# A change to a kernel

A Trainium2 kernel in Tile. Each change is traced through the code before it is run; then its result is given, and at the end why.

## The inputs

From the reference program:

~~~python
D_MODEL = 2048
BATCH = 1
SEQ = 256
DEPTH = 1
N_MEM = 256
MIX_W = D_MODEL // 2
GLA_HEADS = 4
GLA_DV = MIX_W // GLA_HEADS
GLA_DK = GLA_DV // 2
GLA_RANK = 16
GLA_TAU = 16.0
GLA_CHUNK = 64
SB_HEADS = 8
SB_DH = MIX_W // SB_HEADS
SB_BLOCK = 128
MEM_HEADS = 4
MEM_DH = MIX_W // MEM_HEADS
N_BRANCH = 3
D_FF = int(math.ceil(8 * D_MODEL / 3 / 256) * 256)
EPS = 1e-6
SPLIT_SIZES = [
    GLA_HEADS * GLA_DK,
    GLA_HEADS * GLA_DK,
    GLA_HEADS * GLA_DV,
    GLA_HEADS * GLA_DV,
    GLA_RANK,
    SB_HEADS * SB_DH,
    SB_HEADS * SB_DH,
    SB_HEADS * SB_DH,
    MEM_HEADS * MEM_DH,
    N_BRANCH * D_MODEL,
]
IN_W = int(sum(SPLIT_SIZES))
SPLIT_POINTS = [int(p) for p in np.cumsum(SPLIT_SIZES)[:-1]]
kernel_name = "hybrid_gla_stickbreaking_memxattn_gated"
_drawn_inputs = setup_inputs
def setup_inputs(seed: int = 0) -> dict:
    key = jax.random.key(seed)
    ks = jax.random.split(key, 24)
    L, D = DEPTH, D_MODEL
    def w(k, shape, fan_in):
        return jax.random.normal(k, shape, jnp.float32) * (fan_in ** -0.5)
    def gain(k, shape):
        return 1.0 + 0.02 * jax.random.normal(k, shape, jnp.float32)
    return {
        "x": jax.random.normal(ks[0], (BATCH, SEQ, D), jnp.float32),
        "mem": jax.random.normal(ks[1], (BATCH, N_MEM, D), jnp.float32),
        "attn_norm": gain(ks[2], (L, D)),
        "w_in": w(ks[3], (L, D, IN_W), D),
        "gla_w_a2": w(ks[4], (L, GLA_RANK, GLA_HEADS * GLA_DK), GLA_RANK),
        "gla_b_a": 0.1 * jax.random.normal(ks[5], (L, GLA_HEADS * GLA_DK), jnp.float32),
        "gla_out_norm": gain(ks[6], (L, GLA_DV)),
        "w_br_gla": w(ks[7], (L, GLA_HEADS * GLA_DV, D), GLA_HEADS * GLA_DV),
        "sb_q_norm": gain(ks[8], (L, SB_DH)),
        "sb_k_norm": gain(ks[9], (L, SB_DH)),
        "w_br_sb": w(ks[10], (L, SB_HEADS * SB_DH, D), SB_HEADS * SB_DH),
        "mem_norm": gain(ks[11], (L, D)),
        "w_mem_kv": w(ks[12], (L, D, 2 * MEM_HEADS * MEM_DH), D),
        "mem_q_norm": gain(ks[13], (L, MEM_DH)),
        "mem_k_norm": gain(ks[14], (L, MEM_DH)),
        "w_br_mem": w(ks[15], (L, MEM_HEADS * MEM_DH, D), MEM_HEADS * MEM_DH),
        "w_o": w(ks[16], (L, D, D), D),
        "ffn_norm": gain(ks[17], (L, D)),
        "w_gate_up": w(ks[18], (L, D, 2 * D_FF), D),
        "w_down": w(ks[19], (L, D_FF, D), D_FF),
    }
def setup_inputs(seed=0):
    import zlib
    import numpy as np
    out = dict(_drawn_inputs(seed))
    spreads = {}
    factors = {'attn_norm': 3.408,
     'gla_b_a': 4.056,
     'gla_out_norm': 8.0,
     'sb_q_norm': 29.378,
     'sb_k_norm': 25.3,
     'mem_norm': 8.0,
     'mem_q_norm': 8.0,
     'mem_k_norm': 8.0,
     'ffn_norm': 12.112}
    for name, (base, spread) in spreads.items():
        noise = np.random.default_rng([zlib.crc32(name.encode()), seed]).standard_normal(out[name].shape)
        drawn = base * np.exp(spread * noise) if base else spread * noise
        out[name] = __import__('jax').numpy.asarray(drawn.astype(out[name].dtype))
    for name, factor in factors.items():
        out[name] = (out[name] * factor).astype(out[name].dtype)
    return out
~~~

## The kernel

This version passes the check below.

~~~python
from contextlib import ExitStack
import numpy as np
import concourse.bass as bass
import concourse.tile as tile
from concourse import mybir
from concourse._compat import with_exitstack
F32 = mybir.dt.float32
F32R = mybir.dt.float32r
I32 = mybir.dt.int32
AF = mybir.ActivationFunctionType
ALU = mybir.AluOpType
AX = mybir.AxisListType
P = 128
T = 256
D = 2048
KD = D // P
NB = 512
KG = 4
MIX = 1024
GH, GDK, GDV, GR, GC = 4, 128, 256, 16, 64
SH, SD = 8, 128
MH, MD = 4, 256
FF = 5632
EPS = 1e-6
TAU = 16.0
SP = KG
PAD = 96
A_GA = 3072
O_GQ, O_GK, O_GV, O_GR, O_SQ = 0, 512, 1024, 2048, 3072
O_SK, O_SV, O_MQ, O_G = O_SQ + MIX, O_SQ + 2 * MIX, O_SQ + 3 * MIX, O_SQ + 4 * MIX
VECS = {
    "mem_norm": 16,
    "attn_norm": 16,
    "ffn_norm": 16,
    "mem_k_norm": 2,
    "mem_q_norm": 2,
    "gla_out_norm": 2,
    "sb_q_norm": 1,
    "sb_k_norm": 1,
}
C_ID, C_STRICT, C_CAUSAL = 0, P, 2 * P
C_R = 3 * P
R_LATER, R_ONES, R_TRI, R_REST, R_IND = (P * i for i in range(5))
R_W = R_IND + 2
C_W = C_R + R_W
def constants():
    i, j = np.arange(P)[:, None], np.arange(P)[None, :]
    same = (i // GC) == (j // GC)
    blocks = [
        i == j,
        i < j,
        i <= j,
        i > j,
        np.ones((P, P), bool),
        (i <= j) & same,
        i > j,
        (i // GC) == np.arange(P // GC)[None, :],
    ]
    scale = [1, 1, 1, 1, 1, 1 / TAU, 1 / TAU, 1 / TAU]
    return np.concatenate([b.astype(np.float32) * np.float32(s) for b, s in zip(blocks, scale)], 1)
@with_exitstack
def trunk(ctx: ExitStack, tc: tile.TileContext, a, out):
    nc = tc.nc
    PS = bass.MemoryType.PSUM
    dve, act, pe = nc.vector, nc.scalar, nc.tensor
    const = ctx.enter_context(tc.tile_pool(name="const", bufs=1))
    IT = 2 * NB
    dram = ctx.enter_context(tc.tile_pool(name="dram", bufs=1, space=bass.MemoryType.DRAM))
    free_raw, splits, turn = [], [], [0]
    def widen(name, raw, w, side="right"):
        pool = tc.alloc_tile_pool(name=name, bufs=1, side=side, reuse_waits="tile")
        free_raw.extend([(pool, raw, "raw")] * raw)
        splits.extend([(pool, w)] * w)
        return pool
    def give_up(pool):
        for x in (free_raw, splits):
            x[:] = [y for y in x if y[0] is not pool]
    def narrow(pool):
        give_up(pool)
        pool.release()
    pad = tc.alloc_tile_pool(name="pad", bufs=1, side="right")
    pad.tile([P, PAD], F32, name="pad")
    ring1 = widen("ring1", 3, 4)
    gog = tc.alloc_tile_pool(name="gog", bufs=2, side="right")
    small = ctx.enter_context(tc.tile_pool(name="small", bufs=2))
    main = ctx.enter_context(tc.tile_pool(name="main", bufs=1))
    xpool = ctx.enter_context(tc.tile_pool(name="xpool", bufs=1))
    fpool = ctx.enter_context(tc.tile_pool(name="fpool", bufs=1))
    ps = ctx.enter_context(tc.tile_pool(name="ps", bufs=4, space=PS))
    def acc():
        return ps.tile([P, NB], F32, tag="acc", name="acc", bufs=4)
    def tmp():
        return ps.tile([P, NB], F32, tag="tmp", name="tmp", bufs=4)
    background, making = [], set()
    def step():
        while background:
            try:
                return next(background[0])
            except StopIteration:
                background.pop(0)
    def flush():
        while background:
            step()
    def pipelined(stages, n, gap, pause=False):
        for r in range(n + gap * (len(stages) - 1)):
            for i in reversed(range(len(stages))):
                j = r - gap * i
                if 0 <= j < n:
                    stages[i](j)
                    yield
            if pause:
                yield
    def split(hi, lo, src, scale=None):
        if scale is None:
            act.copy(hi, src)
            dve.tensor_tensor(lo, src, hi.bitcast(F32), op=ALU.subtract)
        else:
            act.activation(hi, src, AF.Copy, scale=scale)
            dve.scalar_tensor_tensor(lo, src, scale, hi.bitcast(F32), op0=ALU.mult, op1=ALU.subtract)
    def rsqrt_mean(ss, n, width):
        m = small.tile([P, width], F32, name="rs_m", bufs=4)
        dve.tensor_scalar(m[:], ss, 1.0 / n, EPS, op0=ALU.mult, op1=ALU.add)
        h = small.tile([P, width], I32, name="rs_h", bufs=4)
        dve.tensor_scalar(h[:], m[:].bitcast(I32), 1, None, op0=ALU.logical_shift_right)
        yi = small.tile([P, width], I32, name="rs_i", bufs=4)
        dve.tensor_scalar(yi[:], h[:], float(0x5F3759DF), -1.0, op0=ALU.subtract, op1=ALU.mult)
        y = yi[:].bitcast(F32)
        for k in range(4):
            t = small.tile([P, width], F32, name="rs_t", bufs=4)
            dve.scalar_tensor_tensor(t[:], y, -0.5, y, op0=ALU.mult, op1=ALU.mult)
            dve.tensor_tensor(t[:], t[:], m[:], op=ALU.mult)
            yn = small.tile([P, width], F32, name=f"rs_y{k}", bufs=4)
            dve.scalar_tensor_tensor(yn[:], t[:], 1.5, y, op0=ALU.add, op1=ALU.mult)
            y = yn[:]
        return y
    def loads():
        slot = pool, bufs, tag = free_raw.pop(0)
        return pool.tile([P, KG, NB], F32, tag=tag, name="raw", bufs=bufs), lambda: free_raw.append(slot)
    def parts():
        turn[0] += 1
        pool, n = splits[turn[0] % len(splits)]
        return [pool.tile([P, IT], F32R, tag=f"w{x}", name=f"w{x}", bufs=n) for x in "hl"]
    kit, halves = None, []
    def piece():
        if kit is not None:
            return kit.tile([P, NB], F32, tag="cv", name="cv", bufs=8)
        if not halves:
            two = gog.tile([P, 2, NB], F32, name="two", tag="g_og")
            halves.extend([two[:, 1], two[:, 0]])
        return halves.pop()
    def gemm(xs, w, c0, row0=0, first=(), load=nc.sync.dma_start, fine=False):
        o = [acc() for _ in range(2)]
        nk = len(xs)
        sizes = list(first)
        sizes += [min(KG, nk - k) for k in range(sum(sizes), nk, KG)]
        k0 = 0
        for n in sizes:
            xp = [x() if callable(x) else x for x in xs[k0 : k0 + n]]
            raw, done = loads()
            r0 = row0 + k0
            load(raw[:, :n], w[c0 // NB, :, r0 : r0 + n])
            for g in range(0, n, 2):
                m = min(2, n - g)
                wh, wl = (x[:].rearrange("p (k n) -> p k n", k=2) for x in parts())
                split(wh[:, :m], wl[:, :m], raw[:, g : g + m])
                if g + m == n:
                    done()
                for t in range(2):
                    s = slice(t * P, (t + 1) * P)
                    for j in range(m):
                        xh, xl = xp[g + j]
                        k = k0 + g + j
                        pe.matmul(o[t][:], xh[:, s], wh[:, j], start=k == 0, stop=False)
                        pe.matmul(o[t][:], xh[:, s], wl[:, j], start=False, stop=False)
                        pe.matmul(o[t][:], xl[:, s], wh[:, j], start=False, stop=k == nk - 1)
                    if fine and t == 0:
                        step()
                step()
            k0 += n
        return o
    def sgemm(xs, forms, w, blks, p, row0=0, late=False, moved=True, base=None, end=False):
        nk = len(xs)
        o = {(t, j): acc() for t in range(2) for j in range(2)}
        x0, x1 = tmp(), tmp()
        c, q, loaded, begun = {}, {}, {}, set()
        def load(j, k):
            raw, done = loads()
            n = min(KG, nk - k)
            nc.sync.dma_start(raw[:, :n], w[blks[j], :, row0 + k : row0 + k + n])
            return raw, done
        def mm(dst, xp, wh, wl, last):
            xh, xl = xp
            pe.matmul(dst[:], xh, wh, start=id(dst) not in begun, stop=False, skip_group_check=True)
            begun.add(id(dst))
            pe.matmul(dst[:], xh, wl, start=False, stop=False, skip_group_check=True)
            pe.matmul(dst[:], xl, wh, start=False, stop=last, skip_group_check=True)
        def half(raw, g):
            wh, wl = (x[:].rearrange("p (k n) -> p k n", k=2) for x in parts())
            split(wh, wl, raw[:, g : g + 2])
            return wh, wl
        def prod(dst, left, b, last, *sums):
            for g in range(0, p, 2):
                for to, of in sums:
                    x, y = (q[i][0][:, g : g + 2] for i in (to, of))
                    dve.tensor_tensor(x, x, y, op=ALU.add)
                wh, wl = half(q[b][0], g)
                for i in range(2):
                    mm(dst, left[g + i], wh[:, i], wl[:, i], last and g + i == p - 1)
                step()
        def single(h, t):
            return [[x[:, t * P : (t + 1) * P] for x in xs[h * SP + i]] for i in range(SP)]
        def formed(f):
            return [[x[:, f, i] for x in forms] for i in range(SP)]
        def made():
            while id(forms) in making:
                step()
        def put(at, *src):
            if base and at[0]:
                v = base(at[1])
                dve.tensor_tensor(v, v, src[0][:], op=ALU.add)
                if len(src) > 1:
                    dve.tensor_tensor(v, v, src[1][:], op=ALU.subtract)
                return
            if late or at[0]:
                c[at] = piece()
                dst = c[at][:]
            else:
                dst = o[at][:]
                begun.add(id(o[at]))
            if len(src) == 1:
                act.copy(dst, src[0][:])
            else:
                dve.tensor_tensor(dst, src[0][:], src[1][:], op=ALU.subtract)
        def fetch(i, j, k):
            q[i] = load(j, k)
            loaded.update({(j, k + g): (q[i][0], g, None) for g in range(p, SP, 2)})
        def p1():
            fetch(21, 0, SP)
            prod(x0, single(1, 0), 21, False)
            put((0, 0), x0)
        def p2(last):
            fetch(11, 0, 0)
            prod(o[0, 0], single(0, 0), 11, last)
            if moved and not late:
                nc.gpsimd.dma_start(q[11][0][:, :p], q[21][0][:, :p], accum_op=ALU.add)
        def p3(last):
            if 12 not in q:
                fetch(12, 1, 0)
            prod(o[0, 1], formed(0), 12, last)
        def q4(last):
            prod(o[1, 0], single(0, 1), 11, last, *([] if moved and not late else [(11, 21)]))
        def p5():
            fetch(22, 1, SP)
            prod(x1, formed(1), 21, True, (21, 22))
            c["p5"] = piece()
            act.copy(c["p5"][:], x1[:])
        def p6():
            if 12 not in q:
                fetch(12, 1, 0)
            nc.gpsimd.dma_start(q[22][0][:, :p], q[12][0][:, :p], accum_op=ALU.add)
            prod(x0, formed(2), 21, False, (21, 12))
            put((0, 1), c["p5"], x0)
        def p7():
            prod(x0, formed(3), 22, True)
            put((1, 0), x0)
            put((1, 1), c["p5"], x0)
        def rest(j, k, last):
            if (j, k) not in loaded:
                raw, done = load(j, k)
                loaded.update({(j, k + g): (raw, g, done if g or k + 2 == nk else None) for g in (0, 2)})
            raw, g, done = loaded[j, k]
            wh, wl = half(raw, g)
            if done:
                done()
            for t in range(2):
                for i in range(2):
                    xp = [x[:, t * P : (t + 1) * P] for x in xs[k + i]]
                    mm(o[t, j], xp, wh[:, i], wl[:, i], (t, j) in last and i == 1)
            step()
        r0, r1 = ([(rest, j, k) for k in range(2 * SP, nk, 2)] for j in range(2))
        l21, l22, l11, l12 = (
            [(rest, j, k + g) for g in range(p, SP, 2)] for j, k in ((0, SP), (1, SP), (0, 0), (1, 0))
        )
        a, b, e, f, g, h, i = ((x,) for x in (p1, p2, p3, q4, p5, p6, p7))
        if late:
            seq = [a, *l21, b, *l11, *r0, *r1[:1], (made,), g, *l22, *r1[1:2], h, e, *l12, *r1[2:3], i, f, *r1[3:]]
        elif end:
            seq = [a, *l21, *r0, g, h, *l22, b, *l11, e, *l12, i, f, *r1]
        else:
            seq = [a, *l21, *r0[:2], g, *r0[2:], h, *l22, b, *l11, e, *l12, *r1[:2], i, *r1[2:3], f, *r1[3:]]
        uses = {21: [a, g, h, f, *l21], 22: [g, h, i, *l22], 11: [b, f, *l11], 12: [h, e, *l12]}
        into = {p2: [(0, 0)], p3: [(0, 1)], q4: [(1, 0)]}
        todo = [into.get(x[0], [(t, x[1]) for t in range(2)] if len(x) > 1 else []) for x in seq]
        gone = []
        for n, (what, *args) in enumerate(seq):
            left = {at for later in todo[n + 1 :] for at in later}
            last = [at for at in todo[n] if at not in left]
            what(*args, *([last] if args else [bool(last)] if what in into else []))
            for x, by in uses.items():
                if (what, *args) in by and not any(y in by for y in seq[n + 1 :]):
                    q[x][1]()
            for j in range(2):
                if j not in gone and (p7,) not in seq[n + 1 :] and not {(0, j), (1, j)} & left:
                    gone.append(j)
                    def result(t, j=j):
                        if (t, j) in c:
                            dve.tensor_tensor(c[t, j][:], o[t, j][:], c[t, j][:], op=ALU.add)
                            return c[t, j][:]
                        return o[t, j][:]
                    yield j, result
    def form_tiles():
        return [fpool.tile([P, 4, SP, P], F32R, name=f"s{x}", tag=f"s{x}") for x in "hl"]
    def make_forms(parts, place):
        def add(dst, a, b, op=ALU.add):
            dve.tensor_tensor(dst, a, b, op=op)
        def make():
            a = {}
            for k in range(2):
                for i in range(2):
                    at = piece()
                    a[i, k] = at[:].rearrange("p (k t) -> p k t", k=SP)
                    n = 0
                    for h, l in parts:
                        m = h.shape[1]
                        lo, hi = max(k * SP, n), min((k + 1) * SP, n + m)
                        if lo < hi:
                            add(
                                a[i, k][:, lo - k * SP : hi - k * SP],
                                *(x[:, lo - n : hi - n, i * P : (i + 1) * P].bitcast(F32) for x in (h, l)),
                            )
                        n += m
                    yield
            a11, a12, a21, a22 = a[0, 0], a[0, 1], a[1, 0], a[1, 1]
            for f, dst, x, y, op in (
                (1, a21, a22, a21, ALU.subtract),
                (3, a22, a12, a22, ALU.subtract),
                (2, a12, a21, a12, ALU.subtract),
                (0, a11, a11, a12, ALU.add),
            ):
                add(dst, x, y, op)
                yield
                split(place[0][:, f], place[1][:, f], dst)
                yield
            making.remove(id(place))
        making.add(id(place))
        background.append(make())
        return place
    def transpose(dst, src):
        pe.transpose(dst, src, ident)
    def load_T(tiles, src, gain, stage):
        have, at = set(), []
        for h, l in tiles:
            at += [(h[:, k], l[:, k]) for k in range(h.shape[1])]
        def chunk(k):
            if k not in have:
                g, G = (k, 1) if k < 2 else (k // 2 * 2, 2)
                have.update(range(g, g + G))
                r = stage.tile([P, 2, T], F32, name="xraw", tag="xraw", bufs=6)
                (nc.scalar if g == 0 and src is a["memT"] else nc.sync).dma_start(
                    r[:, :G], src[g * P : (g + G) * P, :].rearrange("(g p) t -> p g t", p=P)
                )
                if g == 0 and src is a["memT"]:
                    first()
                for j in range(G):
                    split(*at[g + j], r[:, j], gain[:, g + j : g + j + 1])
            return at[k]
        return [lambda k=k: chunk(k) for k in range(KD)]
    def token_rstd(name, src, r, n):
        ss = const.tile([P, 2], F32, name=f"{name}_ss")
        for t in range(2):
            raw, done = loads()
            x = raw[:].rearrange("p g n -> p (g n)")
            nc.sync.dma_start(x, src[t * P : (t + 1) * P, :])
            act.activation(x, x, AF.Square, accum_out=ss[:, t : t + 1])
            done()
            yield
        y = rsqrt_mean(ss[:], D, 2)
        dve.tensor_copy(r[:], y)
        dve.tensor_scalar(n[:], y, -1.0, None, op0=ALU.mult)
    def evac(dst, o, rstd):
        for t in range(2):
            act.activation(dst[:, t], o[t][:], AF.Copy, scale=rstd[:, t : t + 1])
    def project(dst, xs, w, c0, rstd):
        for n in range(0, MIX, NB):
            evac(dst[:, :, n : n + NB], gemm(xs, w, c0 + n), rstd)
    def normed_T(dst, src, heads, dim, gain, scratch, wait=0):
        for _ in range(wait):
            yield
        ss = small.tile([P, 2, heads], F32, name="hn_ss")
        for t in range(2):
            for n in range(0, MIX, NB):
                sq = scratch()
                act.activation(sq[:], src[:, t, n : n + NB], AF.Square)
                dve.tensor_reduce(
                    ss[:, t, n // dim : (n + NB) // dim],
                    sq[:].rearrange("p (h d) -> p h d", d=dim),
                    axis=AX.X,
                    op=ALU.add,
                )
            yield
        y = rsqrt_mean(ss[:].rearrange("p t h -> p (t h)"), dim, 2 * heads)
        for t in range(2):
            v = src[:, t].rearrange("p (h d) -> p h d", h=heads)
            dve.tensor_tensor(
                v, v, y[:, t * heads : (t + 1) * heads].unsqueeze(2).to_broadcast([P, heads, dim]), op=ALU.mult
            )
            yield
        yield
        e = dim // P
        for c in range(0, 8, 2 * e):
            for q in range(e):
                p = tmp()
                for i in range(2):
                    ch = c + q + i * e
                    for t in range(2):
                        transpose(p[:, i * T + t * P : i * T + (t + 1) * P], src[:, t, ch * P : (ch + 1) * P])
                d = dst[:, c + q : c + q + e + 1 : e, :]
                act.activation(d, p[:].rearrange("p (c t) -> p c t", c=2), AF.Copy, scale=gain[:, q : q + 1])
                yield
    w_in, w_kv = a["w_in"], a["w_mem_kv"]
    vecs = const.tile([P, sum(VECS.values())], F32, name="vecs")
    def first():
        nc.scalar.dma_start(vecs[:], a["vecs"])
        act.preload_act_table_set("natural_log_exp_and_others")
    gain, i = {}, 0
    for n, cols in VECS.items():
        gain[n] = vecs[:, i : i + cols]
        i += cols
    g_mem, g_attn, g_ffn = gain["mem_norm"], gain["attn_norm"], gain["ffn_norm"]
    g_mk, g_mq, g_sk = gain["mem_k_norm"], gain["mem_q_norm"], gain["sb_k_norm"]
    g_gla = gain["gla_out_norm"]
    opool = tc.alloc_tile_pool(name="mems", bufs=2, side="right", reuse_waits="tile")
    sec = tc.alloc_tile_pool(name="sec", bufs=1)
    def section(name, tag):
        return sec.tile([P, 2, MIX], F32, tag=tag, name=name)
    def pair(name):
        t = main.tile([P, 2, 2, MIX], F32, tag="resid", name=name)
        return t[:, 0], t[:, 1]
    def chunks(t):
        return t.rearrange("p a b -> p (a b)").rearrange("p (c t) -> p c t", c=8)
    free_raw.extend([(fpool, 1, "sh"), (fpool, 1, "sl"), (sec, 1, "d")])
    mk, mkT = section("mk", "a"), chunks(section("mkT", "b")[:])
    mv, mqT = pair("mv_mqT")
    mqT = chunks(mqT)
    mempool = tc.alloc_tile_pool(name="mempool", bufs=2)
    zeros = mempool.tile([P, NB], mybir.dt.bfloat16, name="zeros", bufs=1)
    dve.memset(zeros[:], 0.0)
    idle = tmp()
    for _ in range(10):
        pe.matmul(idle[:], zeros[:, :P], zeros[:], start=True, stop=True)
    def outT():
        return [opool.tile([P, 8, T], F32R, tag="o", name=f"o{x}", bufs=4) for x in "hl"]
    mems = load_T([outT(), outT()], a["memT"], g_mem, mempool)
    cst = const.tile([P, C_R], F32, name="cst")
    cr = const.tile([P, R_W], F32R, name="cr")
    r_mem, nr_mem, r_x, nr_x = (const.tile([P, 2], F32, name=n) for n in ("r_mem", "nr_mem", "r_x", "nr_x"))
    def load_consts():
        raw, done = loads()
        r = raw[:].rearrange("p g n -> p (g n)")
        nc.sync.dma_start(r[:, :C_W], a["consts"])
        act.copy(cst[:], r[:, :C_R])
        act.copy(cr[:], r[:, C_R:C_W])
        done()
        yield
    o = gemm(mems, w_kv, 0, first=(1, 1, 2, 2, 2))
    ident = cst[:, C_ID : C_ID + P]
    strict = cst[:, C_STRICT : C_STRICT + P]
    causal = cst[:, C_CAUSAL : C_CAUSAL + P]
    xtiles = [xpool.tile([P, KD, T], F32R, name=f"xT{x}", tag=f"xT{x}") for x in "hl"]
    xs = load_T([xtiles], a["xT"], g_attn, mempool)
    ind = cr[:, R_IND : R_IND + 2]
    later, ones, tri, rest = (cr[:, i : i + P] for i in (R_LATER, R_ONES, R_TRI, R_REST))
    g_sqs = const.tile([P, 1], F32, name="g_sqs")
    dve.tensor_scalar(g_sqs[:], gain["sb_q_norm"], SD**-0.5, None, op0=ALU.mult)
    background += [token_rstd("mem", a["mem"], r_mem, nr_mem), load_consts()]
    o1 = gemm(mems, w_kv, NB)
    flush()
    evac(mk[:, :, :NB], o, r_mem)
    evac(mk[:, :, NB:], o1, r_mem)
    def load_x():
        for k in range(0, KD, 2):
            xs[k]()
            yield
    background.append(normed_T(mkT, mk, MH, MD, g_mk, lambda: mempool.tile([P, NB], F32, name="hn_sq", tag="hn")))
    background.append(load_x())
    background.append(token_rstd("x", a["x"], r_x, nr_x))
    project(mv, mems, w_kv, MIX, r_mem)
    flush()
    xs = [x() for x in xs]
    give_up(fpool)
    give_up(sec)
    mempool.release()
    att = tc.alloc_tile_pool(name="att", bufs=2)
    pre = widen("pre", 1, 0, "left")
    opool.release()
    def ring(tag, bufs, dtype=F32):
        return att.tile([P, NB], dtype, tag=tag, name=tag, bufs=bufs)
    def ra():
        return ring("ra", 4)
    def rb():
        return ring("rb", 2)
    def rc():
        return ring("rc", 2, F32R)
    def rd():
        return ring("rd", 2, F32R)
    def outside(name):
        return dram.tile([P, 8, T], F32, name=name)
    def put_out(o, c, src):
        for i in range(src.shape[1] // T):
            v = att.tile([P, T], F32, name="out", tag="out", bufs=2)
            act.copy(v[:], src[:, i * T : (i + 1) * T])
            nc.scalar.dma_start(o[:, c + i], v[:])
    def fetch_out(o, place):
        high, low = place
        def work():
            raw, done = loads()
            v = raw[:].rearrange("p g n -> p (g n)").rearrange("p (c t) -> p c t", c=8)
            nc.sync.dma_start(v, o[:])
            yield
            for c in range(0, 8, 4):
                split(high[:, c : c + 4], low[:, c : c + 4], v[:, c : c + 4])
                if c == 4:
                    done()
                yield
        background.append(work())
        return high, low
    od_mem, od_sb = outside("od_mem"), outside("od_sb")
    m_pr, m_prT = {}, {}
    def m_scores(h):
        s = tmp()
        sv = s[:].rearrange("p (t m) -> p t m", t=2)
        for t in range(2):
            for e in range(2):
                c = 2 * h + e
                pe.matmul(sv[:, t], mqT[:, c, t * P : (t + 1) * P], mkT[:, c, :], start=e == 0, stop=e == 1)
        mx = small.tile([P, 2], F32, name="mx")
        dve.tensor_reduce(mx[:], sv, axis=AX.X, op=ALU.max)
        dve.tensor_scalar(mx[:], mx[:], -(MD**-0.5), None, op0=ALU.mult)
        m_pr[h] = pr = ra()[:].rearrange("p (a b) -> p a b", a=2)
        sm = small.tile([P, 2], F32, name="sm")
        for t in range(2):
            act.activation(
                pr[:, t], sv[:, t], AF.Exp, bias=mx[:, t : t + 1], scale=MD**-0.5, accum_out=sm[:, t : t + 1]
            )
        dve.reciprocal(sm[:], sm[:])
        for t in range(2):
            dve.tensor_scalar(pr[:, t], pr[:, t], sm[:, t : t + 1], None, op0=ALU.mult)
    def m_turn(h):
        pr = m_pr.pop(h)
        pt = tmp()
        for m in range(2):
            for t in range(2):
                transpose(pt[:, m * T + t * P : m * T + (t + 1) * P], pr[:, t, m * P : (m + 1) * P])
        m_prT[h] = prT = rb()[:].rearrange("p (a b) -> p a b", a=2)
        act.copy(prT.rearrange("p m t -> p (m t)"), pt[:])
    def m_out(h):
        prT = m_prT.pop(h)
        o = tmp()
        for e in range(2):
            for m in range(2):
                pe.matmul(
                    o[:, e * T : (e + 1) * T],
                    mv[:, m, h * MD + e * P : h * MD + (e + 1) * P],
                    prT[:, m],
                    start=m == 0,
                    stop=m == 1,
                )
        put_out(od_mem, 2 * h, o[:])
    def wide(dst, c0, p=SP):
        for j, result in sgemm(xs, sx, w_in, (c0 // NB, c0 // NB + 1), p):
            for t in range(2):
                v = dst[:, t, j * NB : (j + 1) * NB]
                act.activation(v, result(t), AF.Copy, scale=r_x[:, t : t + 1])
    sx = make_forms([xtiles], form_tiles())
    mq = section("mq", "d")
    evac(mq[:, :, :NB], gemm(xs, w_in, O_MQ), r_x)
    ring_a = widen("ring_a", 2, 2)
    evac(mq[:, :, NB:], gemm(xs, w_in, O_MQ + NB), r_x)
    flush()
    background.append(normed_T(mqT, mq, MH, MD, g_mq, ra, 3))
    background.append(pipelined((m_scores, m_turn, m_out), MH, 1))
    sq = section("sq", "a")
    wide(sq, O_SQ)
    sqT = []
    def q_T():
        sqT.append(chunks(section("sqT", "b")[:]))
        yield from normed_T(sqT[0], sq, SH, SD, g_sqs, ra, 3)
    background.append(q_T())
    sk = section("sk", "d")
    wide(sk, O_SK)
    flush()
    sqT = sqT[0]
    skT_sv = main.tile([P, 2, 2, MIX], F32, tag="resid", name="skT_sv")
    skT, sv_ = chunks(skT_sv[:, 0]), skT_sv[:, 1]
    background.append(normed_T(skT, sk, SH, SD, g_sk, ra, 3))
    wide(sv_, O_SV)
    def sigmoid(dst, o, t, table):
        if table:
            act.activation(dst, o, AF.Sigmoid, scale=r_x[:, t : t + 1])
        else:
            act.activation(dst, o, AF.Exp, scale=nr_x[:, t : t + 1])
            dve.tensor_scalar(dst, dst, 3e38, None, op0=ALU.min)
            act.activation(dst, dst, AF.Ln, bias=1.0)
            act.activation(dst, dst, AF.Exp, scale=-1.0)
    W = 3 * P
    def diagonal(x):
        return x[:, :W].rearrange("p (b q) -> p b q", b=3)[:, 0:3:2, :]
    strict2 = strict.unsqueeze(1).to_broadcast([P, 2, P])
    s_l, s_n = {}, {}
    def s_scores(h):
        z = tmp()
        pe.matmul(z[:, 0:T], skT[:, h, 0:P], sqT[:, h, :], start=True, stop=True)
        pe.matmul(z[:, T:W], skT[:, h, P:T], sqT[:, h, P:T], start=True, stop=True)
        s_l[h] = ls = ra()
        act.activation(ls[:, :W], z[:, :W], AF.Abs)
        act.activation(ls[:, :W], ls[:, :W], AF.Exp, scale=-1.0)
        act.activation(ls[:, :W], ls[:, :W], AF.Ln, bias=1.0)
        nl = rb()
        dve.scalar_tensor_tensor(nl[:, :W], z[:, :W], 0.0, ls[:, :W], op0=ALU.max, op1=ALU.add)
        dve.scalar_tensor_tensor(ls[:, :W], z[:, :W], 0.0, ls[:, :W], op0=ALU.min, op1=ALU.subtract)
        dve.tensor_tensor(diagonal(nl), diagonal(nl), strict2, op=ALU.mult)
        s_n[h] = nh, nlo = rc(), rd()
        split(nh[:, :W], nlo[:, :W], nl[:, :W])
    def s_rest(h):
        ls = s_l[h]
        r = tmp()
        for i, n in enumerate(s_n.pop(h)):
            pe.matmul(r[:, :W], later, n[:, :W], start=i == 0, stop=False)
            pe.matmul(r[:, P:T], ones, n[:, T:W], start=False, stop=i == 1)
        dve.tensor_tensor(ls[:, :W], ls[:, :W], r[:, :W], op=ALU.subtract)
        act.activation(ls[:, :W], ls[:, :W], AF.Exp)
        dve.tensor_tensor(diagonal(ls), diagonal(ls), strict2, op=ALU.mult)
    def s_out(h):
        ls = s_l.pop(h)
        o = tmp()
        pe.matmul(o[:, 0:T], sv_[:, 0, h * SD : (h + 1) * SD], ls[:, 0:T], start=True, stop=False)
        pe.matmul(o[:, P:T], sv_[:, 1, h * SD : (h + 1) * SD], ls[:, T:W], start=False, stop=True)
        put_out(od_sb, h, o[:, :T])
    flush()
    background.append(pipelined((s_scores, s_rest, s_out), SH, 1, True))
    gqk, gv = section("gqk", "a"), section("gv", "d")
    wide(gqk, O_GQ)
    wide(gv, O_GV)
    flush()
    sqT = None
    gr = section("gr", "b")
    for j, result in sgemm(xs, sx, w_in, (O_GR // NB, O_GR // NB + 1), SP):
        for t in range(2):
            sg, o = ra()[:], result(t)
            sigmoid(sg, o, t, False)
            v = gr[:, t, j * NB : (j + 1) * NB]
            act.activation(v, o, AF.Copy, scale=r_x[:, t : t + 1])
            dve.tensor_tensor(v, v, sg, op=ALU.mult)
    narrow(ring_a)
    opool = tc.alloc_tile_pool(name="opool", bufs=4, side="right", reuse_waits="tile")
    narrow(pre)
    gl = tc.alloc_tile_pool(name="gl", bufs=1, reuse_waits="tile")
    def pause(n):
        for _ in range(n):
            yield
    S = [gl.tile([P, GDV], F32, name=f"S{h}", bufs=1) for h in range(GH)]
    o_gla, g_og = [], []
    causal4 = causal.bitcast(I32).unsqueeze(1).to_broadcast([P, GH, P])
    def gla():
        for t in range(2):
            ls, e = ra(), rb()
            for i in range(2):
                nc.scalar.dma_start(e[i * GR : (i + 1) * GR], a["gla_w_a2"])
            nc.scalar.dma_start(ls[:], a["gla_b_a"])
            yield
            u = tmp()
            pe.matmul(u[:], gaT[:, t * P : (t + 1) * P], e[: 2 * GR], start=True, stop=True)
            dve.scalar_tensor_tensor(ls[:], u[:], r_x[:, t : t + 1], ls[:], op0=ALU.mult, op1=ALU.add)
            e = rb()
            act.activation(e[:], ls[:], AF.Abs)
            act.activation(e[:], e[:], AF.Exp, scale=-1.0)
            act.activation(e[:], e[:], AF.Ln, bias=1.0)
            dve.scalar_tensor_tensor(ls[:], ls[:], 0.0, e[:], op0=ALU.min, op1=ALU.subtract)
            lh, ll = rc(), rd()
            split(lh[:], ll[:], ls[:])
            yield from pause(4)
            sums = [(tri, tmp())] + ([(rest, tmp())] if t == 0 else [])
            dc = tmp()
            for w, dst in sums:
                pe.matmul(dst[:], w, lh[:], start=True, stop=False)
                pe.matmul(dst[:], w, ll[:], start=False, stop=True)
            for h in range(GH):
                for i, l in enumerate((lh, ll)):
                    pe.matmul(
                        dc[:, 2 * h : 2 * h + 2], l[:, h * GDK : (h + 1) * GDK], ind, start=i == 0, stop=i == 1
                    )
            b = sums[0][1]
            qe, ke = ra(), ra()
            act.activation(qe[:], b[:], AF.Exp)
            act.activation(ke[:], b[:], AF.Exp, scale=-1.0)
            dec = small.tile([P, 2 * GH], F32, name="g_dec")
            act.activation(dec[:], dc[:, : 2 * GH], AF.Exp)
            dve.scalar_tensor_tensor(qe[:], gqk[:, t, :512], GDK**-0.5, qe[:], op0=ALU.mult, op1=ALU.mult)
            dve.tensor_tensor(ke[:], gqk[:, t, 512:], ke[:], op=ALU.mult)
            if t == 0:
                kd = ra()
                act.activation(kd[:], sums[1][1][:], AF.Exp)
                dve.tensor_tensor(kd[:], gqk[:, t, 512:], kd[:], op=ALU.mult)
            yield from pause(3)
            def turned(src):
                p = tmp()
                for h in range(GH):
                    transpose(p[:, h * P : (h + 1) * P], src[:, h * GDK : (h + 1) * GDK])
                return p[:].rearrange("p (h t) -> p h t", h=GH)
            p = turned(qe)
            qT = ra()[:].rearrange("p (h t) -> p h t", h=GH)
            q2 = rb()[:, :T].rearrange("p (h t) -> p h t", h=GH)
            act.copy(qT[:, :, :GC], p[:, :, :GC])
            first_64 = dec[:].rearrange("p (h c) -> p h c", h=GH)[:, :, :1].to_broadcast([P, GH, GC])
            dve.tensor_tensor(qT[:, :, GC:], p[:, :, GC:], first_64, op=ALU.mult)
            act.copy(q2, p[:, :, GC:])
            yield from pause(2)
            p = turned(ke)
            keT = rb()[:].rearrange("p (h t) -> p h t", h=GH)
            dve.tensor_copy(keT, p)
            yield from pause(3)
            p, p2 = tmp(), tmp()
            for h in range(GH):
                pe.matmul(p[:, h * P : (h + 1) * P], keT[:, h], qT[:, h], start=True, stop=True)
            for h in range(GH):
                pe.matmul(p2[:, h * GC : (h + 1) * GC], keT[:, h], q2[:, h], start=True, stop=True)
            sT = ra()[:].rearrange("p (h t) -> p h t", h=GH)
            nc.gpsimd.memset(sT, 0.0)
            dve.copy_predicated(sT[:GC], causal4[:GC], p[:].rearrange("p (h t) -> p h t", h=GH)[:GC])
            dve.copy_predicated(
                sT[GC:, :, GC:], causal4[GC:, :, GC:], p2[:, :T].rearrange("p (h t) -> p h t", h=GH)[GC:]
            )
            yield from pause(3)
            og = gog.tile([P, GH, GDV], F32, name="g_og", tag="g_og")
            ss = small.tile([P, GH], F32, name="g_ss")
            vh = [gv[:, t, h * GDV : (h + 1) * GDV] for h in range(GH)]
            def pairs_of(into):
                return [into[h // 2][:, h % 2 * GDV : (h % 2 + 1) * GDV] for h in range(GH)]
            ov = pairs_of([tmp(), tmp()])
            for h in range(GH):
                pe.matmul(ov[h], sT[:, h], vh[h], start=h % 2 == 0, stop=t == 0, skip_group_check=True)
                if t == 1:
                    pe.matmul(ov[h], qT[:, h], S[h][:], start=False, stop=True, skip_group_check=True)
            if t == 0:
                d = pairs_of([tmp(), tmp()])
                for h in range(GH):
                    pe.matmul(d[h], kd[:, h * GDK : (h + 1) * GDK], vh[h], start=True, stop=True)
                    act.copy(S[h][:], d[h])
            yield from pause(3)
            for h in range(GH):
                act.activation(og[:, h], ov[h], AF.Square, accum_out=ss[:, h : h + 1])
                dve.tensor_copy(og[:, h], ov[h])
            y = rsqrt_mean(ss[:], GDV, GH)
            yield
            dve.tensor_tensor(og[:], og[:], y.unsqueeze(2).to_broadcast([P, GH, GDV]), op=ALU.mult)
            yield
            ogf = og[:].rearrange("p h d -> p (h d)")
            dve.tensor_tensor(ogf, ogf, gr[:, t], op=ALU.mult)
            yield
            g_og.append(ogf)
    def gla_T():
        o_gla.extend(outT())
        for t, ogf in enumerate(g_og):
            for c in range(0, 8, 4):
                for e_ in range(2):
                    p = tmp()
                    for q in range(2):
                        ch = c + e_ + 2 * q
                        transpose(p[:, q * P : (q + 1) * P], ogf[:, ch * P : (ch + 1) * P])
                    split(
                        *(x[:, c + e_ : c + e_ + 3 : 2, t * P : (t + 1) * P] for x in o_gla),
                        p[:, :T].rearrange("p (c t) -> p c t", c=2),
                        g_gla[:, e_ : e_ + 1],
                    )
                    yield
    steps = gla()
    next(steps)
    at_sb, at_mem = outT(), outT()
    o_mem = fetch_out(od_mem, at_mem)
    raw, done = loads()
    raw = raw[:].rearrange("p g n -> p (g n)")[:, : KD * GR].rearrange("p (k n) -> p k n", k=KD)
    nc.sync.dma_start(raw, a["w_ga"])
    p = tmp()
    w_ga = parts()[0][:, : KD * 2 * GR].rearrange("p (k n) -> p k n", k=KD)
    split(w_ga[:, :, :GR], w_ga[:, :, GR:], raw)
    done()
    for k, x in enumerate(xs):
        for i in range(2):
            pe.matmul(p[: 2 * GR, :T], w_ga[:, k], x[i], start=k + i == 0, stop=(k, i) == (KD - 1, 1))
        if k % 8 == 7:
            step()
    gaT = gl.tile([2 * GR, T], F32, name="gaT", bufs=1)
    dve.tensor_copy(gaT[:], p[: 2 * GR, :T])
    flush()
    background.append(steps)
    def to_chunks(src, n, hi, lo, gain):
        yield
        for c in range(0, 4, 2):
            p = tmp()
            for q in range(2):
                for t in range(2):
                    i = n + (c + q) * P
                    transpose(p[:, q * T + t * P : q * T + (t + 1) * P], src[t][:, i : i + P])
            if gain is None:
                split(*(x[:, c : c + 2].rearrange("p c t -> p (c t)") for x in (hi, lo)), p[:])
            else:
                for q in range(2):
                    i = n // P + c + q
                    split(hi[:, c + q], lo[:, c + q], p[:, q * T : (q + 1) * T], gain[:, i : i + 1])
            yield
    def pairs(t):
        return [(t[0][:, k], t[1][:, k]) for k in range(8)]
    merged = main.tile([P, 2, D], F32, name="merged", tag="resid")
    ysd = dram.tile([P, 2, D], F32, name="ysd")
    for n in range(0, D, NB):
        o = gemm(pairs(o_mem), a["w_br_mem"], n, fine=True)
        for t in range(2):
            act.copy(merged[:, t, n : n + NB], o[t][:])
        if n == NB:
            rest_of = background[:]
            background.clear()
            o_sb = fetch_out(od_sb, at_sb)
            background.extend(rest_of)
    for n in range(0, D, NB):
        if n + NB == D:
            flush()
            gl.release()
            att.release()
            sec.release()
            ring2 = widen("ring2", 3, 1, "left")
            kit = mrg = tc.alloc_tile_pool(name="mrg", bufs=1, reuse_waits="tile")
        o = gemm(pairs(o_sb), a["w_br_sb"], n, fine=True)
        for t in range(2):
            y = gl.tile([P, NB], F32, name="y", tag="y", bufs=2) if kit is None else piece()
            act.copy(y[:], o[t][:])
            nc.gpsimd.dma_start(ysd[:, t, n : n + NB], y[:])
    def merge(m, g, y):
        yield
        if y is None:
            dve.tensor_tensor(m, m, g, op=ALU.mult)
        else:
            dve.tensor_tensor(g, y, g, op=ALU.mult)
            dve.tensor_tensor(m, m, g, op=ALU.add)
    background.append(gla_T())
    tm, later_on = [], []
    for b in (2, 1, 0):
        if b == 0:
            flush()
            xo = pairs(o_gla)
        for n0 in range(0, D, 2 * NB):
            yr = []
            if b == 1:
                for n in (n0, n0 + NB):
                    yr.append(gog.tile([P, 2, NB], F32, name="yr", tag="g_og"))
                    nc.sync.dma_start(yr[-1][:], ysd[:, :, n : n + NB])
            gs = []
            k = (b * D + n0) // NB
            for j, result in sgemm(xs, sx, a["w_gate"], (k, k + 1), 4):
                gs.append([piece()[:] for t in range(2)])
                for t in range(2):
                    g = gs[-1][t]
                    act.activation(g, result(t), AF.Sigmoid, scale=r_x[:, t : t + 1])
                    m = merged[:, t, n0 + j * NB : n0 + (j + 1) * NB]
                    if b:
                        background.append(merge(m, g, yr[j][:, t] if b == 1 else None))
            if b:
                continue
            if n0 > 0:
                sm_ = make_forms(tm[:1], form_tiles())
            for n, g in zip((n0, n0 + NB), gs):
                y = gemm(xo, a["w_br_gla"], n)
                for t in range(2):
                    m = merged[:, t, n : n + NB]
                    dve.tensor_tensor(g[t], y[t][:], g[t], op=ALU.mult)
                    dve.tensor_tensor(m, m, g[t], op=ALU.add)
                if n == n0:
                    tm.append(outT())
                part = [x[:, n // NB % 2 * 4 : n // NB % 2 * 4 + 4] for x in tm[-1]]
                (background if len(tm) == 1 else later_on).append(
                    to_chunks([merged[:, t] for t in range(2)], n, *part, None)
                )
    background[:0] = later_on
    ms = pairs(tm[0]) + pairs(tm[1])
    hh = xpool.tile([P, KD, T], F32R, name="hh", tag="xTh")
    hl = xpool.tile([P, KD, T], F32R, name="hl", tag="xTl")
    x2 = None
    x2d = dram.tile([P, 2, D], F32, name="x2d")
    ss = small.tile([P, 2, 4], F32, name="x2_ss", bufs=1)
    for n0 in range(0, D, 2 * NB):
        xr = []
        for n in (n0, n0 + NB):
            xr.append(gog.tile([P, 2, NB], F32, name="xr", tag="g_og"))
            nc.sync.dma_start(xr[-1][:], a["x"][:, n : n + NB].rearrange("(t p) n -> p t n", p=P))
        for j, result in sgemm(ms, sm_, a["w_o"], (n0 // NB, n0 // NB + 1), SP, late=n0 == 0):
            if x2 is None:
                x2 = main.tile([P, 2, D], F32, name="x2", tag="resid")
            n = n0 + j * NB
            for t in range(2):
                v = x2[:, t, n : n + NB]
                dve.tensor_tensor(v, result(t), xr[j][:, t], op=ALU.add)
                act.activation(xr[j][:, t], v, AF.Square, accum_out=ss[:, t, n // NB : n // NB + 1])
                nc.gpsimd.dma_start(x2d[:, t, n : n + NB], v)
            k = n // P
            background.append(
                to_chunks([x2[:, t] for t in range(2)], n, hh[:, k : k + 4], hl[:, k : k + 4], g_ffn)
            )
    hs = [(hh[:, k], hl[:, k]) for k in range(KD)]
    s2 = small.tile([P, 2], F32, name="s2")
    dve.tensor_reduce(s2[:], ss[:], axis=AX.X, op=ALU.add)
    r2 = const.tile([P, 2], F32, name="r2")
    dve.tensor_copy(r2[:], rsqrt_mean(s2[:], D, 2))
    mrg.release()
    opool.release()
    gog.release()
    ring3 = widen("ring3", 0, 1)
    kit = ffn = tc.alloc_tile_pool(name="ffn", bufs=1, reuse_waits="tile")
    sf = make_forms([(hh, hl)], form_tiles())
    NF = FF // NB
    for part in (range(0, 4), range(4, 8), range(8, NF)):
        fs, tiles = [], []
        for i in part:
            for j, result in sgemm(hs, sf, a["w_gate_up"], (i, NF + i), 4 if i else 2, late=i == 0):
                if j == 0:
                    g = [piece()[:] for t in range(2)]
                    for t in range(2):
                        act.activation(g[t], result(t), AF.Silu, scale=r2[:, t : t + 1])
                    continue
                u = [piece()[:] for t in range(2)]
                for t in range(2):
                    dve.scalar_tensor_tensor(u[t], result(t), r2[:, t : t + 1], g[t], op0=ALU.mult, op1=ALU.mult)
            f = [kit.tile([P, 4, T], F32R, name=f"f{x}", bufs=4) for x in "hl"]
            background.append(to_chunks(u, 0, *f, None))
            tiles.append(f)
            fs += [(f[0][:, k], f[1][:, k]) for k in range(4)]
            if len(tiles) == 2:
                sd = main.tile([P, 2, 4, SP, P], F32R, name="sd", tag="resid")
                sd = make_forms(tiles, [sd[:, 0], sd[:, 1]])
        final = part[-1] == NF - 1
        if final:
            x2s = [fpool.tile([P, D], F32, tag=f"s{x}", name="x2s") for x in "hl"]
            for t in range(2):
                nc.gpsimd.dma_start(x2s[t][:], x2d[:, t])
        for n0 in range(0, D, 2 * NB):
            blks = (n0 // NB, n0 // NB + 1)
            end = final and n0 + 2 * NB == D
            base = (lambda j: x2s[1][:, n0 + j * NB : n0 + (j + 1) * NB]) if final else None
            for j, result in sgemm(
                fs, sd, a["w_down"], blks, 2 if end else SP, row0=4 * part[0], moved=end, base=base, end=end
            ):
                n = n0 + j * NB
                for t in range(2):
                    if not final:
                        v = piece()
                        act.copy(v[:], result(t))
                        nc.gpsimd.dma_start(x2d[:, t, n : n + NB], v[:], accum_op=ALU.add)
                        continue
                    width = NB // 2 if n + NB == D else NB
                    for c in range(0, NB, width):
                        v = x2s[t][:, n + c : n + c + width]
                        dve.tensor_tensor(v, v, result(t)[:, c : c + width], op=ALU.add)
                        q = nc.scalar if (t, n + c + width) == (1, D) else nc.sync
                        q.dma_start(out[t * P : (t + 1) * P, n + c : n + c + width], v)
    for pool in (ffn, ring3, ring2, ring1, pad):
        pool.release()
def kernel(**inputs):
    import concourse.bacc as bacc
    from concourse.bass_utils import run_bass_kernel_spmd
    def cols(v):
        return np.ascontiguousarray(v.reshape(-1, P).T)
    v = {k: np.asarray(x)[0] for k, x in inputs.items()}
    arrays = {
        "x": v["x"],
        "xT": np.ascontiguousarray(v["x"].T),
        "mem": v["mem"],
        "memT": np.ascontiguousarray(v["mem"].T),
        "gla_b_a": np.ascontiguousarray(np.broadcast_to(v["gla_b_a"], (P, v["gla_b_a"].size))),
        "consts": constants(),
    }
    def tiled(w):
        k, n = w.shape
        return np.ascontiguousarray(w.reshape(k // P, P, n // NB, NB).transpose(2, 1, 0, 3))
    w = v["w_in"]
    arrays["w_ga"] = np.ascontiguousarray(w[:, A_GA : A_GA + GR].reshape(KD, P, GR).transpose(1, 0, 2))
    w = np.concatenate([w[:, :A_GA], w[:, A_GA + GR :]], 1)
    arrays["w_in"] = tiled(w[:, :O_G])
    arrays["w_gate"] = tiled(w[:, O_G:])
    arrays["gla_w_a2"] = v["gla_w_a2"]
    arrays["vecs"] = np.concatenate([cols(v[n]) for n in VECS], 1)
    for n in ("w_mem_kv", "w_br_gla", "w_br_sb", "w_br_mem"):
        arrays[n] = tiled(v[n])
    arrays["w_o"] = tiled(v["w_o"])
    arrays["w_gate_up"] = tiled(v["w_gate_up"])
    arrays["w_down"] = tiled(v["w_down"])
    nc = bacc.Bacc("TRN2", target_bir_lowering=False, num_devices=1, dynamic_dma_scratch_size=2048)
    a = {
        n: nc.dram_tensor(f"in_{n}", x.shape, mybir.dt.from_np(x.dtype), kind="ExternalInput").ap()
        for n, x in arrays.items()
    }
    out = nc.dram_tensor("out", (T, D), F32, kind="ExternalOutput").ap()
    with tile.TileContext(nc) as tc:
        trunk(tc, a, out)
    r = run_bass_kernel_spmd(nc, [{f"in_{n}": x for n, x in arrays.items()}], core_ids=[0])
    return r.results[0]["out"][None]
~~~

## The check

Each version is built for the chip and then run in the instruction-level simulator with its race detector on. The run must end, and the outputs must be finite and agree with the reference within bounds. A version can fail by a data race, a semaphore race, a deadlock, NaN or inf, wrong values, a read of memory that it has not written, or a refusal by the build. The simulator fills memory that was never written with NaN and refuses most reads of bytes that still belong to an earlier tile. Tile gives a tile its slot at its first write; tiles of one tag take their slots in the order in which the code first writes them, while other ready work may be reordered; a deadlock over slots is found when the kernel is built. The race detector takes semaphore waits and drains, with what follows from them, as order. Queue order serves between TensorE's matmuls and transposes, except in the row-tile case below; on another engine it does not order a compute instruction's write after an earlier compute instruction's read, whatever the distance. It also counts as data races, when nothing orders them, two engines on one PSUM bank and 32-partition quadrant, reads included; two matmuls from different row tiles of one tiling mode into one bank and quadrant; and two Pool instructions in which different Q7 cores both read or both write the same 16 partitions, the cores being counted from each operand's start partition. A wait on an engine's compute instruction covers its earlier compute instructions. Most reads of SBUF or PSUM bytes last written under another tensor's name are refused, padding included.

## Change 1, to the kernel above

~~~diff
--- before.py
+++ after.py
@@ -210,7 +210,7 @@
         def single(h, t):
             return [[x[:, t * P : (t + 1) * P] for x in xs[h * SP + i]] for i in range(SP)]
         def formed(f):
-            return [[x[:, f, i] for x in forms] for i in range(SP)]
+            return [[x[:, f, i] for x in forms] for i in range(p)]
         def made():
             while id(forms) in making:
                 step()
@@ -310,7 +310,7 @@
                     yield j, result
     def form_tiles():
         return [fpool.tile([P, 4, SP, P], F32R, name=f"s{x}", tag=f"s{x}") for x in "hl"]
-    def make_forms(parts, place):
+    def make_forms(parts, place, p=SP):
         def add(dst, a, b, op=ALU.add):
             dve.tensor_tensor(dst, a, b, op=op)
         def make():
@@ -318,11 +318,11 @@
             for k in range(2):
                 for i in range(2):
                     at = piece()
-                    a[i, k] = at[:].rearrange("p (k t) -> p k t", k=SP)
+                    a[i, k] = at[:].rearrange("p (k t) -> p k t", k=SP)[:, :p]
                     n = 0
                     for h, l in parts:
                         m = h.shape[1]
-                        lo, hi = max(k * SP, n), min((k + 1) * SP, n + m)
+                        lo, hi = max(k * SP, n), min(k * SP + p, n + m)
                         if lo < hi:
                             add(
                                 a[i, k][:, lo - k * SP : hi - k * SP],
@@ -380,9 +380,6 @@
     def evac(dst, o, rstd):
         for t in range(2):
             act.activation(dst[:, t], o[t][:], AF.Copy, scale=rstd[:, t : t + 1])
-    def project(dst, xs, w, c0, rstd):
-        for n in range(0, MIX, NB):
-            evac(dst[:, :, n : n + NB], gemm(xs, w, c0 + n), rstd)
     def normed_T(dst, src, heads, dim, gain, scratch, wait=0):
         for _ in range(wait):
             yield
@@ -438,7 +435,7 @@
         return t[:, 0], t[:, 1]
     def chunks(t):
         return t.rearrange("p a b -> p (a b)").rearrange("p (c t) -> p c t", c=8)
-    free_raw.extend([(fpool, 1, "sh"), (fpool, 1, "sl"), (sec, 1, "d")])
+    free_raw.extend([(fpool, 1, "sl"), (sec, 1, "d")])
     mk, mkT = section("mk", "a"), chunks(section("mkT", "b")[:])
     mv, mqT = pair("mv_mqT")
     mqT = chunks(mqT)
@@ -450,7 +447,8 @@
         pe.matmul(idle[:], zeros[:, :P], zeros[:], start=True, stop=True)
     def outT():
         return [opool.tile([P, 8, T], F32R, tag="o", name=f"o{x}", bufs=4) for x in "hl"]
-    mems = load_T([outT(), outT()], a["memT"], g_mem, mempool)
+    mtiles = [outT(), outT()]
+    mems = load_T(mtiles, a["memT"], g_mem, mempool)
     cst = const.tile([P, C_R], F32, name="cst")
     cr = const.tile([P, R_W], F32R, name="cr")
     r_mem, nr_mem, r_x, nr_x = (const.tile([P, 2], F32, name=n) for n in ("r_mem", "nr_mem", "r_x", "nr_x"))
@@ -473,6 +471,8 @@
     g_sqs = const.tile([P, 1], F32, name="g_sqs")
     dve.tensor_scalar(g_sqs[:], gain["sb_q_norm"], SD**-0.5, None, op0=ALU.mult)
     background += [token_rstd("mem", a["mem"], r_mem, nr_mem), load_consts()]
+    smem = fpool.tile([P, 2, 4, 2, P], F32R, name="smem", tag="sh")
+    smem = make_forms(mtiles[:1], [smem[:, 0], smem[:, 1]], 2)
     o1 = gemm(mems, w_kv, NB)
     flush()
     evac(mk[:, :, :NB], o, r_mem)
@@ -484,7 +484,10 @@
     background.append(normed_T(mkT, mk, MH, MD, g_mk, lambda: mempool.tile([P, NB], F32, name="hn_sq", tag="hn")))
     background.append(load_x())
     background.append(token_rstd("x", a["x"], r_x, nr_x))
-    project(mv, mems, w_kv, MIX, r_mem)
+    mems = [x() for x in mems]
+    for j, result in sgemm(mems, smem, w_kv, (MIX // NB, MIX // NB + 1), 2):
+        for t in range(2):
+            act.activation(mv[:, t, j * NB : (j + 1) * NB], result(t), AF.Copy, scale=r_mem[:, t : t + 1])
     flush()
     xs = [x() for x in xs]
     give_up(fpool)
@@ -571,6 +574,7 @@
             for t in range(2):
                 v = dst[:, t, j * NB : (j + 1) * NB]
                 act.activation(v, result(t), AF.Copy, scale=r_x[:, t : t + 1])
+    halves.clear()
     sx = make_forms([xtiles], form_tiles())
     mq = section("mq", "d")
     evac(mq[:, :, :NB], gemm(xs, w_in, O_MQ), r_x)
~~~

### Trace

1. The hunks in order.
- `formed(f)`: the list shortens from SP to `p` entries.
- `make_forms(..., p=SP)`: new argument. The piece views become `[:, :p]`, and the chunk bound becomes `min(k * SP + p, n + m)`.
- `project` is deleted.
- `free_raw.extend`: `(fpool, 1, "sh")` is dropped, so early raw slots go from 6 to 5.
- `mtiles` names the two `outT()` pairs.
- `smem`: new fpool tile, tag "sh", [P,2,4,2,P] F32R, with its forms queued in `background`.
- The mv projection becomes an `sgemm` with p=2 on `w_kv` blocks 2 and 3, using 4 acc and 2 tmp banks, gog pieces and accumulating DMAs.
- `halves.clear()` runs before `sx`.

2. `formed`. `prod` indexes `left[g + i]` with g in `range(0, p, 2)`, so the largest index is p-1. For p=4 nothing changes. For existing p=2 calls (`w_gate_up` at i=0, the `end` call) two entries of a four-entry form tile are used, as before. With `smem`, `x[:, f, i]` has i in 0..1 and the axis has size 2, so it is in bounds.

3. `make_forms` with default p. `min(k * SP + SP, n + m)` equals the old `min((k+1)*SP, n+m)`, so `sx`, `sm_`, `sf` and `sd` are unaltered.

With p=2 and `mtiles[:1]`, m = 8. At k=0, lo=0 and hi=2. At k=1, lo=4 and hi=min(6,8)=6, so the target slice is 0:2 of a [P,2,128] view. `split(place[0][:, f], place[1][:, f], dst)` then has [P,2,128] on each side. Shapes agree.

Are the columns the right ones? `single` takes chunks h*4+0..1 and `formed` covers chunks 0,1 and 4,5: the same set.

4. Are the mem chunks written before the forms read them? `mems` tiles are written by `split` inside `chunk`, called as `gemm(mems, w_kv, 0, ...)` walks all 16 chunks. `smem` is queued after that, so every read of `mtiles[0]` follows its write under the same tile. This closes.

5. Are the forms finished before `sgemm` consumes them? The non-late sequence does not call `made`. The generator sits behind `token_rstd("mem")` and `load_consts` in `background`. `o1 = gemm(...)` takes 8 steps, and the `flush()` next to it exhausts the rest. All eight form writes (4 forms, high and low) therefore precede the `sgemm`, and `making.remove` has run.

6. Space and names. "sh" was 4·512·4 = 8192 bytes as raw and is 4·4·128·4 = 8192 as a form. `smem` is 2·4·2·128·4 = 8192. No growth. With "sh" gone from `free_raw`, no raw tile competes for that slot. The next "sh" tile is `form_tiles()` for `sx`, first written after `smem`'s last matmul is in the program. Dropping `project` leaves no caller, since its only call went with it.

7. Raw slots: can `free_raw.pop(0)` hit an empty list? Slots are ring1 ×3, "sl", "d" = 5. The plain sequence with p=2, nk=16:
- p1 holds 21; rest(0,6) reads 21.
- rest(0,8) and (0,10) load one and free it: peak 2.
- p5 adds 22; rest(0,12), (0,14): peak 3.
- p6 adds 12: 21, 22, 12.
- rest(1,6), then p2 adds 11: four held.
- p3, then rest(1,2) frees 12: three held.
- rest(1,8) loads one: four; freed at (1,10).
- p7 frees 22; rest(1,12) loads one: three held.
- q4 frees 21 and 11; rest(1,14) ends its raw.

The peak is 4. `token_rstd("x")` takes one raw and returns it with no yield between, so 5 suffices at worst. In `gemm` one raw plus one background raw is 2.

8. Are the loaded leftovers right? `fetch` registers `(j, k + g)` for g=2 only: (0,6) from 21, (1,6) from 22, (0,2) from 11, (1,2) from 12. Their raws hold 4 chunks, and the accumulations touch only `[:, :p]`, chunks 0 and 1. The leftovers in chunks 2 and 3 remain original weights.

9. The algebra for p=2 with `moved`. p5 does 21 += 22. p6 issues the DMA 22 += 12 and does 21 += 12 on VectorE. p2 issues 11 += 21 after its own product, and q4 comes last with no sums. This is the order the plain p=4 calls with `moved` have, on fewer chunks. The DMAs are issued by `nc.gpsimd` with `accum_op`; the Trainium skill ties accumulation to SWDGE, and source and destination are distinct F32 SBUF tiles. Tile orders reads and writes of these tiles.

10. PSUM seeds. `put((0, 0), x0)` has ScalarE write an acc bank, and later matmuls use `start=False`. The Trainium skill's PSUM page says ScalarE and VectorE writes leave the written-bits alone and such a matmul adds only where the bit is set. Did all four acc banks have matmul writes before this earlier place?

`o` takes two banks and stays live until `evac(mk[:, :, :NB], o, r_mem)`. `o1`'s first matmuls on both its tiles come before the first `step()` that emits `token_rstd`, while `evac` needs `r_mem`. So `o1` lands on the other two banks. Both gemms write 512 columns on 128 partitions with `start` on the first matmul, so every bit is set on all four banks. The seeds are added to. A schedule that evacuated `o` before `o1` began would need `r_mem` from loads emitted after `o1`'s own first load.

11. PSUM count. The `sgemm` needs 4 acc; `o` and `o1` have been read by the two `evac` calls before it. It needs 2 tmp, while background `normed_T` holds one at a time out of 4. `x0` and `x1` start with `start=True` because their ids are not in `begun`. No cycle appears.

12. gog pieces, two g_og slots. The forms take four halves: two tiles, both finished at `flush()`. In the `sgemm`, p5 takes one half, `put((1, 0))` one and `put((1, 1))` one: three halves over two new tiles. Their sources are free, since the form splits are emitted earlier.

One half is left. Would it shift parity for the later `two` and `g_og` tiles? `halves.clear()` discards it, so `sx` starts from an empty list as formerly. 4 + 6·3 = 22 halves then end even before `gla()` takes `g_og` tiles. The tile with the unused half is released after its only piece is read by `result`, all emitted before `sx`. No unwritten half is read.

13. Output. `act.activation(mv[:, t, j * NB : ...], result(t), AF.Copy, scale=r_mem[:, t : t + 1])` is [P,512] from PSUM or from a gog piece, legal on ScalarE. j=0 and 1 cover columns 0..1023. `w_kv` has 2048/512 = 4 blocks, and 2 and 3 are `MIX // NB` and the next. `mems = [x() for x in mems]` turns callables into pairs, which `single` and `rest` require. Both yields come once all of a column's contributions are in.

14. Release order. `give_up`, `mempool.release()` and `opool.release()` follow the `sgemm` and its `flush()`, so no mem chunk is read after its pool goes.

15. Weighing. No fault was found. The riskiest new access is the ScalarE-seeded acc bank at this earlier point, closed by `o` and `o1` having filled all four banks with matmuls. Next is the raw count, closed by a peak of 4 plus 1 against 5. One extra Strassen level on four of the sixteen chunks, with split operands, leaves only rounding. The forecast is a pass.

Verdict before the run: it passes the check (chance of passing: 89 in 100).

### Result

The version passed the check. It also gave the right result on a Trainium2 chip.

## Why change 1 passed

A near version deadlocked:

~~~text
DeadlockException: Deadlock detected!
Tile two_1063 (needed by I-1064, InstTensorTensor from kernel.py::315) is waiting for a slot of tag 'g_og' of pool 'gog' (bufs=2); all of that tag's slots are held by two_1026, two_879.
Tile raw_1961 (needed by I-1962, InstDMACopy from kernel.py::189) is waiting for a slot of tag 'raw' (without tag= or offset=, a tile's tag is its name) of pool 'pre' (bufs=1); all of that tag's slots are held by raw_1492.
Tile wh_1571 (needed by I-1573, InstTensorCopy from kernel.py::115) is waiting for a slot of tag 'wh' (without tag= or offset=, a tile's tag is its name) of pool 'ring1' (bufs=4); all of that tag's slots are held by wh_1364, wh_1458, wh_1475, wh_1552.
[cut]
~~~

From that version to this one:

~~~diff
--- before.py
+++ after.py
@@ -575,4 +575,5 @@
                 v = dst[:, t, j * NB : (j + 1) * NB]
                 act.activation(v, result(t), AF.Copy, scale=r_x[:, t : t + 1])
+    halves.clear()
     sx = make_forms([xtiles], form_tiles())
     mq = section("mq", "d")
~~~

The easy break is the spare half that the mv `sgemm` leaves in `halves`. `smem`'s forms take four pieces, exactly two `two` tiles. With p=2 the `sgemm` takes three: `c["p5"]`, (1, 0) and (1, 1). That fills one tile and half of another.

`make_forms` for `sx` then needs four pieces alive together. Without `halves.clear()`, a11 takes the spare half, a21 and a12 share a new tile, and a22 needs a third, while `g_og` has `bufs=2`. a11's tile is freed only after `add(a11, a11, a12)`, and a12 is made from a21, which is made from a22. So a22's first write waits on a slot that cannot be freed before it: a cycle.

The near version differs only by that line, and its message fits: `two_1063`, needed by an InstTensorTensor, waits on `g_og`, held by `two_1026` and `two_879`, likely a22's tile, the a21/a12 tile and the tile with the spare half. The waits on `raw` and `wh` are likely knock-on.

With the line, `sx` starts on fresh tiles: two pieces in each, two slots. The rule, slots held until the last use, comes from the message and the code.

The trace in hindsight. The forecast was right. Step 12 decided it: it counted three halves, saw one left, and closed on `halves.clear()`; 4 + 6·3 = 22 recounts. It asked only about "parity for the later `two` and `g_og` tiles", and did not follow the four live pieces of `sx` across three tiles. Step 15 ranked the PSUM seed as riskiest, so the real hazard was closed by the right line but not named. Step 7's peak of 4, plus one raw for `token_rstd`, against 5 slots recounts, and the pass settles that doubt. Step 10's seed order held in the simulator and in the chip's run.

To carry over. When a change adds users of a helper that hands out half tiles, count the halves left over at each hand-over: a group of pieces that must all be alive together may then straddle one tile more than the pool has slots.
